# A change to a kernel

A Trainium2 kernel in Tile. Each change is traced through the code before it is run; then its result is given, and at the end why.

## The reference

~~~python
import math
import jax, jax.numpy as jnp
from jax import lax
import numpy as np
D_MODEL = 1024
BATCH = 1
SEQ = 512
DEPTH = 1
RET_HEADS = 4
RET_DK = 64
RET_DV = 128
RET_QK = RET_HEADS * RET_DK
RET_V = RET_HEADS * RET_DV
CHUNK = 128
FOX_HEADS = 8
FOX_DH = 64
FOX_W = FOX_HEADS * FOX_DH
Q_BLOCK = 128
D_FF = -(-8 * D_MODEL // (3 * 256)) * 256
ROPE_BASE = 10000.0
EPS = 1e-6
IN_SIZES = (RET_QK, RET_QK, RET_V, RET_V, FOX_W, FOX_W, FOX_W, FOX_HEADS, D_MODEL, D_MODEL)
IN_COLS = sum(IN_SIZES)
kernel_name = "hybrid_retention_fox_gated_block"
def rmsnorm(x, g):
    xf = x.astype(jnp.float32)
    y = xf * lax.rsqrt(jnp.mean(xf * xf, axis=-1, keepdims=True) + EPS)
    return (y * g.astype(jnp.float32)).astype(x.dtype)
def rotary(x, pos):
    half = x.shape[-1] // 2
    inv_freq = 1.0 / (ROPE_BASE ** (jnp.arange(half, dtype=jnp.float32) / half))
    ang = pos[:, None] * inv_freq[None, :]
    cos = jnp.cos(ang)[None, :, None, :]
    sin = jnp.sin(ang)[None, :, None, :]
    xf = x.astype(jnp.float32)
    x1, x2 = xf[..., :half], xf[..., half:]
    return jnp.concatenate([x1 * cos - x2 * sin, x1 * sin + x2 * cos], axis=-1)
def retention_chunkwise(q, k, v):
    B, S, H, dk = q.shape
    dv = v.shape[-1]
    n = S // CHUNK
    log_g = jnp.log1p(-(2.0 ** (-5.0 - jnp.arange(H, dtype=jnp.float32))))
    qc = q.astype(jnp.float32).reshape(B, n, CHUNK, H, dk)
    kc = k.astype(jnp.float32).reshape(B, n, CHUNK, H, dk)
    vc = v.astype(jnp.float32).reshape(B, n, CHUNK, H, dv)
    idx = jnp.arange(CHUNK, dtype=jnp.float32)
    diff = idx[:, None] - idx[None, :]
    decay = jnp.where(diff[None] >= 0, jnp.exp(jnp.maximum(diff, 0.0)[None] * log_g[:, None, None]), 0.0)
    scores = jnp.einsum('bnihd,bnjhd->bnhij', qc, kc) * decay[None, None]
    intra = jnp.einsum('bnhij,bnjhe->bnihe', scores, vc)
    zeta = jnp.exp((CHUNK - 1.0 - idx)[None, :] * log_g[:, None])
    chunk_kv = jnp.einsum('bnjhd,hj,bnjhe->bnhde', kc, zeta, vc)
    g_chunk = jnp.exp(CHUNK * log_g)[:, None, None]
    def step(r_prev, kv):
        return g_chunk * r_prev + kv, r_prev
    r0 = jnp.zeros((B, H, dk, dv), jnp.float32)
    _, states = lax.scan(step, r0, jnp.moveaxis(chunk_kv, 1, 0))
    states = jnp.moveaxis(states, 0, 1)
    xi = jnp.exp((idx + 1.0)[None, :] * log_g[:, None]).T
    inter = jnp.einsum('bnihd,bnhde->bnihe', qc, states) * xi[None, None, :, :, None]
    return (intra + inter).reshape(B, S, H, dv)
def forgetting_attention(q, k, v, log_f):
    B, S, H, d = q.shape
    nb = S // Q_BLOCK
    scale = 1.0 / math.sqrt(d)
    c = jnp.cumsum(log_f, axis=1).transpose(0, 2, 1)
    qh = q.transpose(0, 2, 1, 3)
    kh = k.transpose(0, 2, 1, 3)
    vh = v.transpose(0, 2, 1, 3)
    qb = qh.reshape(B, H, nb, Q_BLOCK, d).transpose(2, 0, 1, 3, 4)
    cb = c.reshape(B, H, nb, Q_BLOCK).transpose(2, 0, 1, 3)
    pos_k = jnp.arange(S)
    def block(args):
        i, q_blk, c_blk = args
        s = jnp.einsum('bhqd,bhkd->bhqk', q_blk, kh).astype(jnp.float32) * scale
        s = s + c_blk[..., None] - c[:, :, None, :]
        pos_q = i * Q_BLOCK + jnp.arange(Q_BLOCK)
        mask = pos_k[None, :] <= pos_q[:, None]
        s = jnp.where(mask[None, None], s, -jnp.inf)
        p = jax.nn.softmax(s, axis=-1)
        return jnp.einsum('bhqk,bhkd->bhqd', p.astype(vh.dtype), vh)
    out = lax.map(block, (jnp.arange(nb), qb, cb))
    return out.transpose(1, 2, 0, 3, 4).reshape(B, H, S, d).transpose(0, 2, 1, 3)
def split_cols(z):
    offs = np.cumsum(np.array(IN_SIZES))[:-1].tolist()
    return jnp.split(z, offs, axis=-1)
def setup_inputs(seed: int = 0) -> dict:
    key = jax.random.key(seed)
    ks = jax.random.split(key, 16)
    f32 = jnp.float32
    nrm = lambda k, shp: jax.random.normal(k, shp, f32)
    L = DEPTH
    return {
        "x": nrm(ks[0], (BATCH, SEQ, D_MODEL)),
        "g_mix": 1.0 + 0.02 * nrm(ks[1], (L, D_MODEL)),
        "w_in": nrm(ks[2], (L, D_MODEL, IN_COLS)) * D_MODEL ** -0.5,
        "b_forget": 1.0 + 0.5 * nrm(ks[3], (L, FOX_HEADS)),
        "g_ret_norm": 1.0 + 0.02 * nrm(ks[4], (L, RET_V)),
        "w_ret_o": nrm(ks[5], (L, RET_V, D_MODEL)) * RET_V ** -0.5,
        "g_fox_q": 1.0 + 0.02 * nrm(ks[6], (L, FOX_DH)),
        "g_fox_k": 1.0 + 0.02 * nrm(ks[7], (L, FOX_DH)),
        "w_fox_o": nrm(ks[8], (L, FOX_W, D_MODEL)) * FOX_W ** -0.5,
        "w_out": nrm(ks[9], (L, D_MODEL, D_MODEL)) * D_MODEL ** -0.5,
        "g_ffn": 1.0 + 0.02 * nrm(ks[10], (L, D_MODEL)),
        "w_gate": nrm(ks[11], (L, D_MODEL, D_FF)) * D_MODEL ** -0.5,
        "w_up": nrm(ks[12], (L, D_MODEL, D_FF)) * D_MODEL ** -0.5,
        "w_down": nrm(ks[13], (L, D_FF, D_MODEL)) * D_FF ** -0.5,
    }
def reference(x, g_mix, w_in, b_forget, g_ret_norm, w_ret_o, g_fox_q, g_fox_k, w_fox_o,
              w_out, g_ffn, w_gate, w_up, w_down):
    B, S, _ = x.shape
    pos = jnp.arange(S, dtype=jnp.float32)
    for l in range(DEPTH):
        h = rmsnorm(x, g_mix[l])
        z = h @ w_in[l]
        q_r, k_r, v_r, gt_r, q_f, k_f, v_f, f_f, a_r, a_f = split_cols(z)
        q_r = rotary(q_r.reshape(B, S, RET_HEADS, RET_DK), pos)
        k_r = rotary(k_r.reshape(B, S, RET_HEADS, RET_DK), pos) * (RET_DK ** -0.5)
        v_r = v_r.reshape(B, S, RET_HEADS, RET_DV)
        o_r = retention_chunkwise(q_r, k_r, v_r)
        mu = jnp.mean(o_r, axis=-1, keepdims=True)
        var = jnp.mean(jnp.square(o_r - mu), axis=-1, keepdims=True)
        o_r = ((o_r - mu) * lax.rsqrt(var + EPS)).reshape(B, S, RET_V) * g_ret_norm[l].astype(jnp.float32)
        o_r = (jax.nn.silu(gt_r.astype(jnp.float32)) * o_r).astype(x.dtype)
        y_r = o_r @ w_ret_o[l]
        q_f = rmsnorm(q_f.reshape(B, S, FOX_HEADS, FOX_DH), g_fox_q[l])
        k_f = rmsnorm(k_f.reshape(B, S, FOX_HEADS, FOX_DH), g_fox_k[l])
        v_f = v_f.reshape(B, S, FOX_HEADS, FOX_DH)
        log_f = jax.nn.log_sigmoid(f_f.astype(jnp.float32) + b_forget[l].astype(jnp.float32))
        o_f = forgetting_attention(q_f, k_f, v_f, log_f).reshape(B, S, FOX_W).astype(x.dtype)
        y_f = o_f @ w_fox_o[l]
        merged = (jax.nn.sigmoid(a_r.astype(jnp.float32)) * y_r.astype(jnp.float32)
                  + jax.nn.sigmoid(a_f.astype(jnp.float32)) * y_f.astype(jnp.float32)).astype(x.dtype)
        x = x + merged @ w_out[l]
        h2 = rmsnorm(x, g_ffn[l])
        ff = (jax.nn.silu(h2 @ w_gate[l]) * (h2 @ w_up[l])) @ w_down[l]
        x = x + ff
    return x
_drawn_inputs = setup_inputs
def setup_inputs(seed=0):
    import zlib
    import numpy as np
    out = dict(_drawn_inputs(seed))
    spreads = {}
    factors = {'g_mix': 3.226, 'g_ret_norm': 8.0, 'g_fox_q': 8.0, 'g_fox_k': 8.0, 'g_ffn': 11.645}
    for name, (base, spread) in spreads.items():
        noise = np.random.default_rng([zlib.crc32(name.encode()), seed]).standard_normal(out[name].shape)
        drawn = base * np.exp(spread * noise) if base else spread * noise
        out[name] = __import__('jax').numpy.asarray(drawn.astype(out[name].dtype))
    for name, factor in factors.items():
        out[name] = (out[name] * factor).astype(out[name].dtype)
    return out
~~~

## The kernel

This version passes the check below. Lines that stand in the diff are not repeated here, as marked.

~~~python
import math
from contextlib import ExitStack
import numpy as np
import concourse.bass as bass
import concourse.tile as tile
from concourse import mybir
from concourse._compat import with_exitstack
F32 = mybir.dt.float32
F32R = mybir.dt.float32r
I32 = mybir.dt.int32
BF16 = mybir.dt.bfloat16
AF = mybir.ActivationFunctionType
ALU = mybir.AluOpType
AX = mybir.AxisListType
P = 128
D = 1024
S = 512
NT = S // P
# ... lines 19 to 25 stand in the diff
NEG = -1e30
C_ID = 0
C_GMIX = C_ID + P
C_GFFN = C_GMIX + NK
# ... lines 30 to 37 stand in the diff
C_EARLY = C_MASK + P
C_COS = 0
# ... lines 40 to 48 stand in the diff
    act, mm = nc.scalar.activation, nc.tensor.matmul
    def f32(ap):
        return ap.bitcast(F32)
    cst = tc.alloc_tile_pool(name="cst", bufs=1, side="left")
    wp = tc.alloc_tile_pool(name="wp", bufs=1, side="left")
# ... lines 54 to 59 stand in the diff
    ps = tc.alloc_tile_pool(name="ps", bufs=2, space=PS)
    def bank(tag):
        return ps.tile([P, 512], F32, name=tag, tag=tag, bufs=2)
    ce = cst.tile([P, C_EARLY], F32, name="ce")
    nc.scalar.dma_start(out=ce, in_=c_early)
    ident = ce[:, C_ID:C_ID + P]
    def rsqrt(dst, ss, inv_n, shape, nm):
        v = sm.tile(shape, F32, name=nm + "v", tag=nm + "v")
        yi = sm.tile(shape, I32, name=nm + "y", tag=nm + "y")
        a = sm.tile(shape, F32, name=nm + "a", tag=nm + "a")
        y = yi.bitcast(F32)
        ts(out=v, in0=ss, scalar1=inv_n, scalar2=EPS, op0=ALU.mult, op1=ALU.add)
        ts(out=yi, in0=v.bitcast(I32), scalar1=1, scalar2=None, op0=ALU.logical_shift_right)
        ts(out=yi, in0=yi, scalar1=-1.0, scalar2=float(0x5F3759DF), op0=ALU.mult, op1=ALU.add)
        for i in range(3):
            stt(out=a, in0=y, scalar=-0.5, in1=y, op0=ALU.mult, op1=ALU.mult)
            tt(out=a, in0=a, in1=v, op=ALU.mult)
# ... lines 77 to 88 stand in the diff
        else:
            w = width // len(gain)
            for i, g in enumerate(gain):
                sl = slice(i * w, (i + 1) * w)
                act(out=h[:, sl], in_=raw[:, sl], func=AF.Copy, scale=g)
                stt(out=l[:, sl], in0=raw[:, sl], scalar=g, in1=f32(h)[:, sl], op0=ALU.mult, op1=ALU.subtract)
        return h, l
    def split_w(src, width=1024, gain=None):
        return split_raw(load_w(src, width), width, gain)
    def gmix(k):
        return ce[:, C_GMIX + k:C_GMIX + k + 1]
    def gffn(k):
        return ce[:, C_GFFN + k:C_GFFN + k + 1]
    def three(o, sh, sl, mh, ml, first, last):
        mm(o, lhsT=sh, rhs=mh, start=first, stop=False)
        mm(o, lhsT=sh, rhs=ml, start=False, stop=False)
        mm(o, lhsT=sl, rhs=mh, start=False, stop=last)
    def split_ps(src, h, l):
        nc.scalar.copy(out=h, in_=src)
        tt(out=l, in0=src, in1=f32(h), op=ALU.subtract)
    xh = hp.tile([P, NK, S], F32R, name="xh")
    xl = hp.tile([P, NK, S], F32R, name="xl")
    ss1 = cst.tile([P, NT], F32, name="ss1")
    rstd1 = cst.tile([P, NT], F32, name="rstd1")
    xts = [rtok.tile([P, 2, D], F32, name="xt", tag=f"rtok{t2}") for t2 in range(2)]
    xts = [xts[t // 2][:, t % 2, :] for t in range(NT)]
    def load_x(t):
        nc.sync.dma_start(out=xts[t], in_=x[t * P:(t + 1) * P, :])
    def turn_x(t):
        for half in range(2):
            pt = bank(("tp", "sc")[half])
            for j in range(4):
                k = half * 4 + j
                nc.tensor.transpose(out=pt[:, j * P:(j + 1) * P], in_=xts[t][:, k * P:(k + 1) * P], identity=ident)
            ptv = pt.rearrange("p (j q) -> p j q", j=4)
            split_ps(ptv, xh[:, half * 4:half * 4 + 4, t * P:(t + 1) * P], xl[:, half * 4:half * 4 + 4, t * P:(t + 1) * P])
    def stat_x(t):
        junk = ftok.tile([P, D], BF16, name="junk", tag="sq", bufs=1)
        act(out=junk, in_=xts[t], func=AF.Square, accum_out=ss1[:, t:t + 1])
        rsqrt(rstd1[:, t:t + 1], ss1[:, t:t + 1], 1.0 / D, [P, 1], "n1")
    load_x(0)
    raws = [load_w(w_tok[2, u]) for u in range(2)]
    load_x(1)
    raws += [load_w(w_tok[2, 2])]
    load_x(2)
    load_x(3)
    turn_x(0)
    first_units = [split_raw(r, 1024, [gmix(2 * u), gmix(2 * u + 1)]) for u, r in enumerate(raws)]
    first_units.append(split_w(w_tok[2, 3], 1024, [gmix(6), gmix(7)]))
    stat_x(0)
    for t in range(1, NT):
        turn_x(t)
# ... lines 141 to 155 stand in the diff
        for t in range(NT):
            rb = sm.tile([P, P], F32, name="rb", tag="rb")
            ts(out=rb, in0=ones, scalar1=r[:, t:t + 1], scalar2=None, op0=ALU.mult)
            nc.tensor.transpose(out=pb[:, t * P:(t + 1) * P], in_=rb, identity=ident)
        nc.scalar.copy(out=dst, in_=pb)
    def tok_group(src, evac, cuts=((0, 512),), us=None):
        width = 2 * cuts[-1][1]
        if us is None:
            us = [split_w(src[u], width, [gmix(2 * u), gmix(2 * u + 1)]) for u in range(4)]
        us = [(h[:, :width].rearrange("p (k c) -> p k c", k=2), l[:, :width].rearrange("p (k c) -> p k c", k=2)) for h, l in us]
        for t in range(NT):
            tq = slice(t * P, (t + 1) * P)
            accs = []
            for a, b in cuts:
                acc = bank("acc")
                for k in range(NK):
                    h, l = us[k // 2]
                    three(acc[:, :b - a], xh[:, k, tq], xl[:, k, tq], h[:, k % 2, a:b], l[:, k % 2, a:b], k == 0, k == NK - 1)
                accs.append(acc)
            evac(t, accs)
    def evac_to(dst, func):
        def f(t, accs):
            act(out=dst[:, t, :], in_=accs[0], func=func, scale=rstd1[:, t:t + 1])
        return f
    rz = rtok.tile([P, NT, 512], F32, name="rz", tag="rz")
    vr = rtok.tile([P, NT, 512], F32, name="vr", tag="rtok0")
    gs = rtok.tile([P, NT, 512], F32, name="gs", tag="rtok1")
    tok_group(None, evac_to(rz, AF.Copy), us=first_units)
    tok_group(w_tok[3], evac_to(vr, AF.Copy))
    tok_group(w_tok[4], evac_to(gs, AF.Silu))
    orh = orp.tile([P, RH, S], F32R, name="orh")
    orl = orp.tile([P, RH, S], F32R, name="orl")
# ... lines 188 to 194 stand in the diff
        z5 = rz[:, t, :].rearrange("p (a h s d) -> p a h s d", a=2, h=RH, s=2)
        z1, z2 = z5[:, :, :, 0, :], z5[:, :, :, 1, :]
        c = cosv[:, t].broadcast_to([P, 2, RH, 32])
        s = sinv[:, t].broadcast_to([P, 2, RH, 32])
        rot = rwk.tile([P, 512], F32, name="rot", tag="rot")
        r5 = rot.rearrange("p (a h s d) -> p a h s d", a=2, h=RH, s=2)
        ta = rwk.tile([P, 2, RH, 32], F32, name="ta", tag="ta", bufs=1)
        tb = rwk.tile([P, 2, RH, 32], F32, name="tb", tag="tb", bufs=1)
        gp.tensor_tensor(out=ta, in0=z1, in1=c, op=ALU.mult)
        gp.tensor_tensor(out=tb, in0=z2, in1=s, op=ALU.mult)
        gp.tensor_tensor(out=r5[:, :, :, 0, :], in0=ta, in1=tb, op=ALU.subtract)
        td = rwk.tile([P, 2, RH, 32], F32, name="td", tag="ta", bufs=1)
        tcc = rwk.tile([P, 2, RH, 32], F32, name="tcc", tag="tb", bufs=1)
# ... lines 208 to 228 stand in the diff
            rows = slice(e * 64, (e + 1) * 64)
            sp = bank("sc")
            for a in range(2):
                mm(sp[:, a * P:(a + 1) * P], lhsT=rT[rows, 2 + a, :], rhs=rT[rows, a, :], start=True, stop=True)
            tt(out=sT[:, e * 256:(e + 1) * 256], in0=sp[:, 0:256], in1=dec[:, e * 256:(e + 1) * 256], op=ALU.mult)
            o[e] = bank("av")
            for a in range(2):
                h = 2 * a + e
                os = slice(a * P, (a + 1) * P)
                mm(o[e][:, os], lhsT=sT[:, (2 * e + a) * P:(2 * e + a + 1) * P], rhs=vr[:, t, h * P:(h + 1) * P], start=True, stop=t == 0)
                if t:
                    mm(o[e][:, os], lhsT=rT[rows, 4 + a, :], rhs=st[rows, a, :], start=False, stop=True)
        o = [o[h % 2][:, (h // 2) * P:(h // 2 + 1) * P] for h in range(RH)]
        if t < NT - 1:
            kv = bank("tp")
            for h in range(RH):
                rows = slice((h % 2) * 64, (h % 2 + 1) * 64)
                mm(kv[rows, (h // 2) * P:(h // 2 + 1) * P], lhsT=kz[:, h * RDK:(h + 1) * RDK], rhs=vr[:, t, h * P:(h + 1) * P], start=True, stop=True)
            sn = rwk.tile([P, 2, P], F32, name="sn", tag="sn")
            if t == 0:
                nc.vector.tensor_copy(out=sn, in_=kv[:, 0:256].rearrange("p (a e) -> p a e", a=2))
            else:
                for a in range(2):
                    stt(out=sn[:, a, :], in0=st[:, a, :], scalar=ce[:, C_GCH + a:C_GCH + a + 1], in1=kv[:, a * P:(a + 1) * P], op0=ALU.mult, op1=ALU.add)
            st = sn
        mv = sm.tile([P, RH, 2], F32, name="mv", tag="mv")
        bs = sm.tile([P, RH, 6], F32, name="bs", tag="bs")
        r4 = sm.tile([P, RH], F32, name="r4", tag="r4")
        for h in range(RH):
            nc.vector.bn_stats(out=bs[:, h, :], in_=o[h])
            nc.vector.bn_aggr(out=mv[:, h, :], in_=bs[:, h, :])
        rsqrt(r4, mv[:, :, 1], 1.0, [P, RH], "n4")
        og = rwk.tile([P, 512], F32, name="og", tag="og", bufs=1)
        for h in range(RH):
            hs = slice(h * P, (h + 1) * P)
            ts(out=og[:, hs], in0=o[h], scalar1=mv[:, h, 0:1], scalar2=r4[:, h:h + 1], op0=ALU.subtract, op1=ALU.mult)
        tt(out=og, in0=og, in1=gs[:, t, :], op=ALU.mult)
        pt = bank("tp")
        for h in range(RH):
            nc.tensor.transpose(out=pt[:, h * P:(h + 1) * P], in_=og[:, h * P:(h + 1) * P], identity=ident)
# ... lines 269 to 284 stand in the diff
    lff = lf.rearrange("p t h -> p (t h)")
    stt(out=fa, in0=fzf, scalar=-1.0, in1=fzf, op0=ALU.mult, op1=ALU.max)
    act(out=fa, in_=fa, func=AF.Exp, scale=-1.0)
    act(out=fa, in_=fa, func=AF.Ln, bias=1.0)
    stt(out=lff, in0=fzf, scalar=0.0, in1=fa, op0=ALU.min, op1=ALU.subtract)
    cps = bank("tp")
    for t in range(NT):
# ... lines 292 to 367 stand in the diff
            hv, lv = (v[:, :1024].rearrange("p (k c) -> p k c", k=4) for v in (h, l))
            for k in range(4):
                fs = slice(m2 * P, (m2 + 1) * P)
                three(acc, hv[:, k, fs], lv[:, k, fs], mh[:, kk, :], ml[:, kk, :], kk == 0, kk == nk - 1)
                kk += 1
    sig = {}
    def gates(mp):
        for g in range(2):
            us = [split_w(w_a[g, mp, u], 1024, [gmix(4 * u + i) for i in range(4)]) for u in range(2)]
# ... lines 377 to 394 stand in the diff
        for m2 in range(2):
            m = 2 * mp + m2
            ar = bank("sc")
            feat(ur, orh, orl, 4, m2, ar)
            af = bank("av")
            feat(uf, ofh, ofl, 4, m2, af)
            s0, s1 = sig[0, m], sig[1, m]
            act(out=s0, in_=s0, func=AF.Sigmoid)
            act(out=s1, in_=s1, func=AF.Sigmoid)
            tt(out=s0, in0=ar, in1=s0, op=ALU.mult)
            tt(out=s1, in0=af, in1=s1, op=ALU.mult)
            tt(out=s0, in0=s0, in1=s1, op=ALU.add)
            nc.scalar.copy(out=mgh[:, m, :], in_=s0)
            tt(out=mgl[:, m, :], in0=s0, in1=f32(mgh)[:, m, :], op=ALU.subtract)
    sgp.release()
    ofp.release()
    orp.release()
    xp = tc.alloc_tile_pool(name="xp", bufs=1, side="right")
    xgh = xp.tile([P, NK, S], F32R, name="xgh")
    xgl = xp.tile([P, NK, S], F32R, name="xgl")
    x1 = xp.tile([P, NT, D], F32, name="x1")
    r2 = xp.tile([P, S], F32, name="r2")
    ss2 = xp.tile([P, NT], F32, name="ss2")
    rstd2 = xp.tile([P, NT], F32, name="rstd2")
    for mp in range(4):
        us = [split_w(w_o[mp, u]) for u in range(2)]
        for m2 in range(2):
            m = 2 * mp + m2
            acc = bank(("acc", "av")[m2])
            feat(us, mgh, mgl, NK, m2, acc)
            xn = xp.tile([P, S], F32, name="xn", tag="xn", bufs=2)
            tt(out=xn, in0=acc, in1=f32(xl)[:, m, :], op=ALU.add)
            tt(out=xn, in0=xn, in1=f32(xh)[:, m, :], op=ALU.add)
            act(out=xgh[:, m, :], in_=xn, func=AF.Copy, scale=gffn(m))
            stt(out=xgl[:, m, :], in0=xn, scalar=gffn(m), in1=f32(xgh)[:, m, :], op0=ALU.mult, op1=ALU.subtract)
            pt = bank("tp")
            for t in range(NT):
                nc.tensor.transpose(out=pt[:, t * P:(t + 1) * P], in_=xn[:, t * P:(t + 1) * P], identity=ident)
            nc.scalar.copy(out=x1[:, :, m * P:(m + 1) * P], in_=pt.rearrange("p (t f) -> p t f", t=NT))
    for t in range(NT):
        junk = xp.tile([P, D], BF16, name="junk2", tag="junk2", bufs=1)
        act(out=junk, in_=x1[:, t, :], func=AF.Square, accum_out=ss2[:, t:t + 1])
    rsqrt(rstd2, ss2, 1.0 / D, [P, NT], "n2")
    broadcast_cols(rstd2, r2)
    mgp.release()
    hp.release()
    fp = tc.alloc_tile_pool(name="fp", bufs=1, side="left")
    pf = fp.tile([P, NF, S], F32, name="pf")
    turn = 0
    for fp2 in range(NF // 2):
        gts = []
        us = [split_w(w_gu[0, fp2, u]) for u in range(2)]
        for m2 in range(2):
            acc = bank(("acc", "sc", "av")[turn % 3])
            turn += 1
            feat(us, xgh, xgl, NK, m2, acc)
            gt = fp.tile([P, S], F32, name="gt", tag="fa", bufs=5)
            tt(out=gt, in0=acc, in1=r2, op=ALU.mult)
            act(out=gt, in_=gt, func=AF.Silu)
            gts.append(gt)
        us = [split_w(w_gu[1, fp2, u]) for u in range(2)]
        for m2 in range(2):
            acc = bank(("acc", "sc", "av")[turn % 3])
            turn += 1
            feat(us, xgh, xgl, NK, m2, acc)
            up = fp.tile([P, S], F32, name="up", tag="fb", bufs=5)
            tt(out=up, in0=acc, in1=r2, op=ALU.mult)
            nc.gpsimd.tensor_tensor(out=pf[:, 2 * fp2 + m2, :], in0=up, in1=gts[m2], op=ALU.mult)
    accs = [bank(("tp", "acc", "sc", "av")[b // 2]) for b in range(8)]
    TAIL = 4
    parts = []
    def down(k, b):
        t, c = b // 2, b % 2
        h, l, ph, pl = parts[k]
        three(accs[b], ph[:, t * P:(t + 1) * P], pl[:, t * P:(t + 1) * P], h[:, c * 512:(c + 1) * 512], l[:, c * 512:(c + 1) * 512], k == 0, k == NF - 1)
    for k in range(NF):
        h, l = split_w(w_dn[k])
        ph = fp.tile([P, S], F32R, name="ph", tag="fa", bufs=5)
        pl = fp.tile([P, S], F32R, name="pl", tag="fb", bufs=5)
        nc.scalar.copy(out=ph, in_=pf[:, k, :])
        tt(out=pl, in0=pf[:, k, :], in1=f32(ph), op=ALU.subtract)
        parts.append((h, l, ph, pl))
        if k < NF - TAIL:
            for b in range(8):
                down(k, b)
    for b in range(8):
        for k in range(NF - TAIL, NF):
            down(k, b)
        t, c = b // 2, b % 2
        cs = slice(c * 512, (c + 1) * 512)
        ot = fp.tile([P, 512], F32, name="ot", tag="fa", bufs=5)
        tt(out=ot, in0=accs[b], in1=x1[:, t, cs], op=ALU.add)
        nc.sync.dma_start(out=out[t * P:(t + 1) * P, cs], in_=ot)
# ... lines 488 to 493 stand in the diff
    f = np.float32
    half = RDK // 2
    inv = (f(1.0) / (f(10000.0) ** (np.arange(half, dtype=f) / f(half)))).astype(f)
    ang = (np.arange(S, dtype=f)[:, None] * inv[None, :]).astype(f).astype(np.float64)
    lg = np.log1p(-(2.0 ** (-5.0 - np.arange(RH)))).astype(f)
    idx = np.arange(P, dtype=f)
    ex = lambda a: np.exp(a.astype(f).astype(np.float64)).astype(f)
    def rope(a):
        a = a.astype(f).reshape(NT, P, half).transpose(1, 0, 2)
# ... lines 503 to 509 stand in the diff
    tri = np.triu(np.ones((P, P), f))
    mask = np.where(idx[None, :] <= idx[:, None], 0, NEG).astype(f)
    return {
        "ident": np.eye(P, dtype=f), "xi": xi, "zeta": zeta, "gch": gchp, "tri": tri, "mask": mask,
        "cos": rope(np.cos(ang)), "sin": rope(np.sin(ang)), "dec": np.concatenate([dec[0], dec[2], dec[1], dec[3]], 1),
    }
_CONST = _constants()
_OUTS = [((S, D), "float32")]
# ... lines 518 to 541 stand in the diff
        "w_gu": np.stack([fm(a["w_gate"][0]), fm(a["w_up"][0])]),
        "w_dn": a["w_down"][0].reshape(NF, P, D),
    }
    return {k: np.ascontiguousarray(v) for k, v in r.items()}
def kernel(**inputs):
    import concourse.bacc as _bacc
    from concourse.bass_utils import run_bass_kernel_spmd as _run
    nc = _bacc.Bacc("TRN2", target_bir_lowering=False, num_devices=1)
    arrays, args = {}, []
    for name, v in _layout(inputs).items():
        arrays[f"in_{name}_dram"] = v
        args.append(nc.dram_tensor(f"in_{name}_dram", v.shape, mybir.dt.from_np(v.dtype), kind="ExternalInput").ap())
    for i, (shape, dtype) in enumerate(_OUTS):
        args.append(nc.dram_tensor(f"out_{i}_dram", shape, mybir.dt.from_np(np.dtype(dtype)), kind="ExternalOutput").ap())
    with tile.TileContext(nc) as tc:
        block_kernel(tc, *args)
    r = _run(nc, [arrays], core_ids=[0])
    return r.results[0]["out_0_dram"].reshape(1, S, D)
~~~

## The check

Each version is built for the chip and then run in the instruction-level simulator with its race detector on. The run must end, and the outputs must be finite and agree with the reference within bounds. A version can fail by a data race, a semaphore race, a deadlock, NaN or inf, wrong values, a read of memory that it has not written, or a refusal by the build. The simulator fills memory that was never written with NaN and refuses most reads of bytes that still belong to an earlier tile. Tile gives a tile its slot at its first write; tiles of one tag take their slots in the order in which the code first writes them, while other ready work may be reordered; a deadlock over slots is found when the kernel is built. The race detector takes semaphore waits and drains, with what follows from them, as order. Queue order serves between TensorE's matmuls and transposes, except in the row-tile case below; on another engine it does not order a compute instruction's write after an earlier compute instruction's read, whatever the distance. It also counts as data races, when nothing orders them, two engines on one PSUM bank and 32-partition quadrant, reads included; two matmuls from different row tiles of one tiling mode into one bank and quadrant; and two Pool instructions in which different Q7 cores both read or both write the same 16 partitions, the cores being counted from each operand's start partition. A wait on an engine's compute instruction covers its earlier compute instructions. Most reads of SBUF or PSUM bytes last written under another tensor's name are refused, padding included.

## Change 1, to the kernel above

~~~diff
--- before.py
+++ after.py
@@ -19,7 +19,7 @@
 NK = D // P
 RH, RDK, RDV = 4, 64, 128
 FH, FD = 8, 64
-FA = FD + 2
+CB = (0, 128, 384, 768, 1280)
 DFF = 2816
 NF = DFF // P
 EPS = 1e-6
@@ -30,8 +30,7 @@
 C_BF = C_GFFN + NK
 C_GQ = C_BF + FH
 C_GK = C_GQ + 1
-C_XI = C_GK + 1
-C_ZETA = C_XI + RH
+C_ZETA = C_GK + 1
 C_GCH = C_ZETA + RH
 C_TRI = C_GCH + 2
 C_MASK = C_TRI + P
@@ -40,9 +39,10 @@
 C_SIN = C_COS + NT * 2 * 32
 C_DEC = C_SIN + NT * 2 * 32
 C_GRET = C_DEC + RH * P
-C_LATE = C_GRET + RH * RDV
+C_XI = C_GRET + RH * RDV
+C_LATE = C_XI + 2 * P
 @with_exitstack
-def block_kernel(ctx: ExitStack, tc, x, c_early, c_late, w_vf, w_tok, w_a, w_y, w_o, w_gu, w_dn, out):
+def block_kernel(ctx: ExitStack, tc, x, c_early, c_late, w_qf, w_tok, w_a, w_y, w_o, w_gu, w_dn, out):
     nc = tc.nc
     PS = bass.MemoryType.PSUM
     tt, ts, stt = nc.vector.tensor_tensor, nc.vector.tensor_scalar, nc.vector.scalar_tensor_tensor
@@ -54,6 +54,7 @@
     hp = tc.alloc_tile_pool(name="hp", bufs=1, side="left")
     ftok = tc.alloc_tile_pool(name="ftok", bufs=1, side="left")
     rtok = tc.alloc_tile_pool(name="rtok", bufs=1, side="left")
+    drp = tc.alloc_tile_pool(name="drp", bufs=1, space=bass.MemoryType.DRAM)
     rwk = tc.alloc_tile_pool(name="rwk", bufs=2, side="left")
     sm = ctx.enter_context(tc.tile_pool(name="sm", bufs=2, side="right"))
     orp = tc.alloc_tile_pool(name="orp", bufs=1, side="right")
@@ -77,12 +78,12 @@
             stt(out=dst if i == 2 else y, in0=a, scalar=1.5, in1=y, op0=ALU.add, op1=ALU.mult)
     WU = 1040
     def load_w(src, width=1024):
-        raw = wp.tile([P, WU], F32, name="raw", tag="raw", bufs=3)
+        raw = wp.tile([P, WU], F32, name="raw", tag="raw", bufs=2)
         nc.sync.dma_start(out=raw[:, :width], in_=src)
         return raw
     def split_raw(raw, width=1024, gain=None):
-        h = wp.tile([P, WU], F32R, name="wh", tag="wh", bufs=6)
-        l = wp.tile([P, WU], F32R, name="wl", tag="wl", bufs=6)
+        h = wp.tile([P, WU], F32R, name="wh", tag="wh", bufs=5)
+        l = wp.tile([P, WU], F32R, name="wl", tag="wl", bufs=5)
         if gain is None:
             nc.scalar.copy(out=h[:, :width], in_=raw[:, :width])
             tt(out=l[:, :width], in0=raw[:, :width], in1=f32(h)[:, :width], op=ALU.subtract)
@@ -141,15 +142,11 @@
         stat_x(t)
     cl = rtok.tile([P, C_LATE], F32, name="cl")
     nc.scalar.dma_start(out=cl, in_=c_late)
-    identb = cst.tile([P, P], BF16, name="identb")
-    maskb = cst.tile([P, P], BF16, name="maskb")
     ones = cst.tile([P, P], F32, name="ones")
-    nc.gpsimd.tensor_copy(out=identb, in_=ident)
-    nc.gpsimd.tensor_copy(out=maskb, in_=ce[:, C_MASK:C_MASK + P])
     nc.gpsimd.memset(ones, 1.0)
+    mask = ce[:, C_MASK:C_MASK + P]
     gq = cst.tile([P, 1], F32, name="gq")
-    nc.gpsimd.tensor_copy(out=gq, in_=ce[:, C_GQ:C_GQ + 1])
-    nc.gpsimd.tensor_scalar_mul(gq[0:FD], gq[0:FD], FD ** -0.5)
+    nc.gpsimd.tensor_scalar_mul(gq, ce[:, C_GQ:C_GQ + 1], FD ** -0.5)
     gk = ce[:, C_GK:C_GK + 1]
     def broadcast_cols(r, dst):
         pb = bank("tp")
@@ -188,7 +185,8 @@
     cosv = cl[:, C_COS:C_SIN].rearrange("p (t a o d) -> p t a o d", t=NT, a=2, o=1)
     sinv = cl[:, C_SIN:C_DEC].rearrange("p (t a o d) -> p t a o d", t=NT, a=2, o=1)
     dec = cl[:, C_DEC:C_GRET]
-    gret = cl[:, C_GRET:C_LATE]
+    gret = cl[:, C_GRET:C_XI]
+    xiT = cl[:, C_XI:C_LATE].rearrange("p (a q) -> p a q", a=2)
     st = None
     for t in range(NT):
         gp = nc.gpsimd
@@ -208,21 +206,16 @@
         gp.tensor_tensor(out=tcc, in0=z1, in1=s, op=ALU.mult)
         gp.tensor_tensor(out=td, in0=z2, in1=c, op=ALU.mult)
         gp.tensor_tensor(out=r5[:, :, :, 1, :], in0=tcc, in1=td, op=ALU.add)
-        qx = rwk.tile([P, 256], F32, name="qx", tag="qx")
         kz = rwk.tile([P, 256], F32, name="kz", tag="kz")
-        for dst, src, o in ((qx, rot[:, 0:256], C_XI), (kz, rot[:, 256:512], C_ZETA)):
-            gp.tensor_tensor(out=dst.rearrange("p (h d) -> p h d", h=RH), in0=src.rearrange("p (h d) -> p h d", h=RH),
-                             in1=ce[:, o:o + RH].rearrange("p (h o) -> p h o", o=1).broadcast_to([P, RH, RDK]), op=ALU.mult)
+        gp.tensor_tensor(out=kz.rearrange("p (h d) -> p h d", h=RH), in0=rot[:, 256:512].rearrange("p (h d) -> p h d", h=RH),
+                         in1=ce[:, C_ZETA:C_ZETA + RH].rearrange("p (h o) -> p h o", o=1).broadcast_to([P, RH, RDK]), op=ALU.mult)
         gp.tensor_tensor(out=gs[:, t, :], in0=gs[:, t, :], in1=gret, op=ALU.mult)
         rT = rwk.tile([P, 6, P], F32, name="rT", tag="rT")
         pt = bank("tp")
         for j in range(4):
             nc.tensor.transpose(out=pt[:, j * P:(j + 1) * P], in_=rot[:, j * P:(j + 1) * P], identity=ident)
         nc.scalar.copy(out=rT[:, 0:4, :], in_=pt.rearrange("p (j q) -> p j q", j=4))
-        pt = bank("tp")
-        for j in range(2):
-            nc.tensor.transpose(out=pt[:, j * P:(j + 1) * P], in_=qx[:, j * P:(j + 1) * P], identity=ident)
-        nc.vector.tensor_copy(out=rT[:, 4:6, :], in_=pt[:, 0:256].rearrange("p (j q) -> p j q", j=2))
+        tt(out=rT[:, 4:6, :], in0=rT[:, 0:2, :], in1=xiT, op=ALU.mult)
         sT = rwk.tile([P, 512], F32, name="sT", tag="sT")
         o = [None, None]
         for e in range(2):
@@ -269,16 +262,29 @@
         tq = slice(t * P, (t + 1) * P)
         split_ps(pt.rearrange("p (h q) -> p h q", h=RH), orh[:, :, tq], orl[:, :, tq])
     vf = ftok.tile([P, NT, FH * FD], F32, name="vf")
+    qf = ftok.tile([P, NT, FH * FD], F32, name="qf")
+    kf = ftok.tile([P, NT, FH * FD], F32, name="kf")
     fz = ftok.tile([P, NT, FH], F32, name="fz")
-    def evac_vf(t, accs):
+    def norm_heads(z):
+        sq = ftok.tile([P, 512], F32, name="sq", tag="sq", bufs=1)
+        act(out=sq, in_=z, func=AF.Square)
+        s8 = sm.tile([P, FH], F32, name="s8", tag="s8")
+        r8 = sm.tile([P, FH], F32, name="r8", tag="r8")
+        nc.vector.tensor_reduce(out=s8, in_=sq.rearrange("p (h d) -> p h d", h=FH), axis=AX.X, op=ALU.add)
+        rsqrt(r8, s8, 1.0 / FD, [P, FH], "n8")
+        z3 = z.rearrange("p (h d) -> p h d", h=FH)
+        nc.gpsimd.tensor_tensor(out=z3, in0=z3, in1=r8.rearrange("p (h o) -> p h o", o=1).broadcast_to([P, FH, FD]), op=ALU.mult)
+    def evac_qf(t, accs):
         a, b = accs
         sc = rstd1[:, t:t + 1]
-        act(out=vf[:, t, 0:260], in_=a[:, 0:260], func=AF.Copy, scale=sc)
-        act(out=vf[:, t, 260:512], in_=b[:, 0:252], func=AF.Copy, scale=sc)
-        stt(out=fz[:, t, :], in0=b[:, 252:260], scalar=sc, in1=ce[:, C_BF:C_BF + FH], op0=ALU.mult, op1=ALU.add)
-    tok_group(w_vf, evac_vf, ((0, 260), (260, 520)))
-    qf = ftok.tile([P, NT, FH, FA], F32, name="qf")
-    kf = ftok.tile([P, NT, FH, FA], F32, name="kf")
+        act(out=qf[:, t, 0:256], in_=a[:, 0:256], func=AF.Copy, scale=sc)
+        act(out=qf[:, t, 256:512], in_=b[:, 0:256], func=AF.Copy, scale=sc)
+        stt(out=fz[:, t, :], in0=b[:, 256:264], scalar=sc, in1=ce[:, C_BF:C_BF + FH], op0=ALU.mult, op1=ALU.add)
+        norm_heads(qf[:, t, :])
+    def evac_kf(t, accs):
+        act(out=kf[:, t, :], in_=accs[0], func=AF.Copy, scale=rstd1[:, t:t + 1])
+        norm_heads(kf[:, t, :])
+    tok_group(w_qf, evac_qf, ((0, 256), (256, 520)))
     fzf = fz.rearrange("p t h -> p (t h)")
     fa = ftok.tile([P, NT * FH], F32, name="fa")
     lf = ftok.tile([P, NT, FH], F32, name="lf")
@@ -292,76 +298,95 @@
         for j in range(t + 1):
             lhs = ce[:, C_TRI:C_TRI + P] if j == t else ones
             mm(cps[:, t * FH:(t + 1) * FH], lhsT=lhs, rhs=lf[:, j, :], start=j == 0, stop=j == t)
-    cv = cps[:, 0:NT * FH].rearrange("p (t h) -> p t h", t=NT)
-    nc.vector.tensor_copy(out=qf[:, :, :, FD], in_=cv)
-    nc.vector.tensor_scalar_mul(kf[:, :, :, FD + 1], cv, -1.0)
-    nc.gpsimd.memset(qf[:, :, :, FD + 1], 1.0)
-    nc.gpsimd.memset(kf[:, :, :, FD], 1.0)
-    def evac_qk(dst):
-        def f(t, accs):
-            acc, sc = accs[0], rstd1[:, t:t + 1]
-            z = dst[:, t, :, 0:FD]
-            sq = ftok.tile([P, 512], F32, name="sq", tag="sq", bufs=1)
-            act(out=z, in_=acc.rearrange("p (h d) -> p h d", h=FH), func=AF.Copy, scale=sc)
-            act(out=sq, in_=acc, func=AF.Square, scale=sc)
-            s8 = sm.tile([P, FH], F32, name="s8", tag="s8")
-            r8 = sm.tile([P, FH], F32, name="r8", tag="r8")
-            nc.vector.tensor_reduce(out=s8, in_=sq.rearrange("p (h d) -> p h d", h=FH), axis=AX.X, op=ALU.add)
-            rsqrt(r8, s8, 1.0 / FD, [P, FH], "n8")
-            nc.gpsimd.tensor_tensor(out=z, in0=z, in1=r8.rearrange("p (h o) -> p h o", o=1).broadcast_to([P, FH, FD]), op=ALU.mult)
-        return f
-    tok_group(w_tok[0], evac_qk(qf))
-    tok_group(w_tok[1], evac_qk(kf))
+    cs = ftok.tile([P, NT, FH], F32, name="cs")
+    nc.vector.tensor_copy(out=cs, in_=cps[:, 0:NT * FH].rearrange("p (t h) -> p t h", t=NT))
+    pc = bank("tp")
+    for t in range(NT):
+        nc.tensor.transpose(out=pc[0:FH, t * P:(t + 1) * P], in_=cs[:, t, :], identity=ident)
+    cT = ftok.tile([FH, S], F32, name="cT")
+    nc.vector.tensor_copy(out=cT, in_=pc[0:FH, :])
+    cd = drp.tile([FH, S], F32, name="cd")
+    nc.sync.dma_start(out=cd, in_=cT)
+    tok_group(w_tok[1], evac_kf)
     rwk.release()
     rtok.release()
     fwk = tc.alloc_tile_pool(name="fwk", bufs=2, side="left")
     ofp = tc.alloc_tile_pool(name="ofp", bufs=1, side="right")
     sgp = tc.alloc_tile_pool(name="sgp", bufs=1, side="right")
     r1 = sgp.tile([P, S], F32, name="r1")
-    broadcast_cols(rstd1, r1)
     ofh = ofp.tile([P, 4, S], F32R, name="ofh")
     ofl = ofp.tile([P, 4, S], F32R, name="ofl")
-    op = None
-    for h in range(FH):
-        qT = fwk.tile([FA, S], F32, name="qT", tag="qT", bufs=2)
-        kT = fwk.tile([FA, S], F32, name="kT", tag="kT", bufs=2)
-        for dst, src, g in ((kT, kf, gk), (qT, qf, gq)):
-            pt = bank("tp")
-            for t in range(NT):
-                nc.tensor.transpose(out=pt[0:FA, t * P:(t + 1) * P], in_=src[:, t, h, :], identity=ident)
-            ts(out=dst, in0=pt[0:FA, :], scalar1=g[0:FA], scalar2=None, op0=ALU.mult)
+    def fox_bias(h):
+        cb = fwk.tile([P, CB[-1]], F32, name="cb", tag="cb", bufs=2)
+        for i in range(NT):
+            nc.sync.dma_start(out=cb[:, CB[i]:CB[i + 1]], in_=cd[h:h + 1, :(i + 1) * P].broadcast_to([P, (i + 1) * P]))
+        for i in range(NT):
+            d = slice(CB[i + 1] - P, CB[i + 1])
+            nc.gpsimd.tensor_tensor(out=cb[:, d], in0=cb[:, d], in1=mask, op=ALU.add)
+        return cb
+    def fox_scores(a):
+        tq = [fwk.tile([P, S], F32R, name="tq", tag=f"tq{e}", bufs=1) for e in range(2)]
+        tk = [fwk.tile([P, S], F32R, name="tk", tag=f"tk{e}", bufs=1) for e in range(2)]
+        kl = fwk.tile([P, S], F32R, name="kl", tag="kl", bufs=1)
+        ra, rb = slice(0, FD), slice(FD, P)
+        pk = bank("tp")
+        for t in range(NT):
+            nc.tensor.transpose(out=pk[:, t * P:(t + 1) * P], in_=kf[:, t, a * P:(a + 1) * P], identity=ident)
+        pq = bank("tp")
+        for t in range(NT):
+            nc.tensor.transpose(out=pq[:, t * P:(t + 1) * P], in_=qf[:, t, a * P:(a + 1) * P], identity=ident)
+        for e, (r, o) in enumerate(((ra, rb), (rb, ra))):
+            act(out=tk[e][r], in_=pk[r], func=AF.Copy, scale=gk[r])
+            act(out=tq[e][r], in_=pq[r], func=AF.Copy, scale=gq[r])
+            act(out=tk[e][o], in_=pk[r], func=AF.Copy, scale=gk[r])
+            stt(out=kl[r], in0=pk[r], scalar=gk[r], in1=f32(tk[e])[r], op0=ALU.mult, op1=ALU.subtract)
+            stt(out=tq[e][o], in0=pq[r], scalar=gq[r], in1=f32(tq[e])[r], op0=ALU.mult, op1=ALU.subtract)
+        pTs = []
+        for e, r in enumerate((ra, rb)):
+            cb = fox_bias(2 * a + e)
+            pT = fwk.tile([P, 5 * 384], F32, name="pT", tag="pT", bufs=3)
+            pTs.append(pT)
+            for i in range(NT):
+                n = (i + 1) * P
+                m = max(n, 256)
+                qs = slice(i * P, n)
+                sc = bank("sc")
+                mm(sc[:, :m], lhsT=tq[e][:, qs], rhs=tk[e][:, :m], start=True, stop=False)
+                mm(sc[:, :m], lhsT=tq[e][r, qs], rhs=kl[r, :m], start=False, stop=True)
+                pr = fwk.tile([P, S], F32, name="pr", tag="pr", bufs=3)
+                nm = sm.tile([P, 1], F32, name="nm", tag="nm", bufs=4)
+                rs = sm.tile([P, 1], F32, name="rs", tag="rs", bufs=4)
+                ri = sm.tile([P, 1], F32, name="ri", tag="ri", bufs=4)
+                nc.vector.tensor_tensor_reduce(out=pr[:, :n], in0=cb[:, CB[i]:CB[i + 1]], in1=sc[:, :n], scale=-1.0, scalar=3e38,
+                                               op0=ALU.add, op1=ALU.min, accum_out=nm)
+                act(out=pr[:, :n], in_=pr[:, :n], func=AF.Exp, scale=-1.0, bias=nm, accum_out=rs)
+                nc.vector.reciprocal(out=ri, in_=rs)
+                ts(out=pr[:, :n], in0=pr[:, :n], scalar1=ri, scalar2=None, op0=ALU.mult)
+                pt = bank("tp")
+                for j in range(i + 1):
+                    nc.tensor.transpose(out=pt[:, j * P:(j + 1) * P], in_=pr[:, j * P:(j + 1) * P], identity=ident)
+                dst = pT_block(pT, i)
+                src = pt[:, :n].rearrange("p (j q) -> p j q", j=i + 1)
+                if i == 3:
+                    nc.vector.tensor_copy(out=dst, in_=src)
+                else:
+                    nc.scalar.copy(out=dst, in_=src)
+        return pTs
+    def pT_block(pT, i):
+        return pT[:, i * P:i * P + (i + 1) * 384].rearrange("p (j c) -> p j c", c=384)[:, :, 0:P]
+    def fox_values(a, pTs):
         av = bank("av")
-        rs = sm.tile([P, NT], F32, name="rs", tag="rs")
-        for i in range(NT):
-            n = (i + 1) * P
-            sc = bank("sc")
-            mm(sc[:, :n], lhsT=qT[:, i * P:n], rhs=kT[:, :n], start=True, stop=False)
-            mm(sc[:, i * P:n], lhsT=identb, rhs=maskb, start=False, stop=True)
-            nm = sm.tile([P, 1], F32, name="nm", tag="nm", bufs=4)
-            nc.vector.tensor_reduce(out=nm, in_=sc[:, :n], axis=AX.X, op=ALU.max, negate=True)
-            pr = fwk.tile([P, S], F32, name="pr", tag="pr", bufs=3)
-            act(out=pr[:, :n], in_=sc[:, :n], func=AF.Exp, bias=nm, accum_out=rs[:, i:i + 1])
-            pt = bank("tp")
-            for j in range(i + 1):
-                nc.tensor.transpose(out=pt[:, j * P:(j + 1) * P], in_=pr[:, j * P:(j + 1) * P], identity=ident)
-            pT = fwk.tile([P, S], F32, name="pT", tag="pT", bufs=3)
-            if i % 2:
-                nc.scalar.copy(out=pT[:, :n], in_=pt[:, :n])
-            else:
-                nc.vector.tensor_copy(out=pT[:, :n], in_=pt[:, :n])
-            for j in range(i + 1):
-                mm(av[:, i * FD:(i + 1) * FD], lhsT=pT[:, j * P:(j + 1) * P], rhs=vf[:, j, h * FD:(h + 1) * FD], start=j == 0, stop=j == i)
-        ri = sm.tile([P, NT], F32, name="ri", tag="ri")
-        nc.vector.reciprocal(out=ri, in_=rs)
-        if h % 2 == 0:
-            op = fwk.tile([P, NT, P], F32, name="op", tag="op", bufs=2)
-        tt(out=op[:, :, (h % 2) * FD:(h % 2 + 1) * FD], in0=av[:, 0:NT * FD].rearrange("p (t d) -> p t d", t=NT),
-           in1=ri.rearrange("p (t o) -> p t o", o=1).broadcast_to([P, NT, FD]), op=ALU.mult)
-        if h % 2:
-            pt = bank("tp")
-            for t in range(NT):
-                nc.tensor.transpose(out=pt[:, t * P:(t + 1) * P], in_=op[:, t, :], identity=ident)
-            split_ps(pt, ofh[:, h // 2, :], ofl[:, h // 2, :])
+        for j in range(NT):
+            for e in range(2):
+                mm(av[e * FD:(e + 1) * FD, j * P:], lhsT=vf[:, j, (2 * a + e) * FD:(2 * a + e + 1) * FD],
+                   rhs=pTs[e][:, j * 512:j * 384 + 512], start=j == 0, stop=j == NT - 1)
+        split_ps(av, ofh[:, a, :], ofl[:, a, :])
+    pTs = fox_scores(0)
+    tok_group(w_tok[0], evac_to(vf, AF.Copy))
+    broadcast_cols(rstd1, r1)
+    fox_values(0, pTs)
+    for a in range(1, 4):
+        fox_values(a, fox_scores(a))
     def feat(src_units, mh, ml, nk, m2, acc):
         kk = 0
         for h, l in src_units:
@@ -377,18 +402,17 @@
             for m2 in range(2):
                 acc = bank("acc")
                 feat(us, xh, xl, NK, m2, acc)
-                sg = sgp.tile([P, S], F32, name="sg", tag="sg", bufs=8)
+                sg = sgp.tile([P, S], F32, name="sg", tag="sg", bufs=5)
                 tt(out=sg, in0=acc, in1=r1, op=ALU.mult)
                 sig[g, 2 * mp + m2] = sg
     gates(0)
-    gates(1)
     fwk.release()
     ftok.release()
     mgp = tc.alloc_tile_pool(name="mgp", bufs=1, side="left")
     mgh = mgp.tile([P, NK, S], F32R, name="mgh")
     mgl = mgp.tile([P, NK, S], F32R, name="mgl")
     for mp in range(4):
-        if mp > 1:
+        if mp > 0:
             gates(mp)
         ur = [split_w(w_y[0, mp])]
         uf = [split_w(w_y[1, mp])]
@@ -488,6 +512,7 @@
     fp.release()
     xp.release()
     ps.release()
+    drp.release()
     wp.release()
     cst.release()
 def _constants():
@@ -503,7 +528,7 @@
         return np.stack([a, a * f(RDK ** -0.5)], 2).reshape(P, NT * 2 * half)
     diff = idx[None, :] - idx[:, None]
     dec = [np.where(diff >= 0, ex(np.maximum(diff, 0) * lg[h]), 0).astype(f) for h in range(RH)]
-    xi = np.stack([ex((idx + f(1)) * lg[h]) for h in range(RH)], 1)
+    xi = np.stack([np.concatenate([np.tile(ex((idx + f(1)) * lg[2 * a + e]), (RDK, 1)) for e in range(2)]) for a in range(2)], 1).reshape(P, 2 * P)
     zeta = np.stack([ex((f(P - 1) - idx) * lg[h]) for h in range(RH)], 1)
     gch = ex(f(P) * lg)
     gchp = np.stack([np.repeat(gch[2 * a:2 * a + 2], 64) for a in range(2)], 1)
@@ -518,24 +543,21 @@
 def _layout(i):
     a = {k: np.asarray(v) for k, v in i.items()}
     f = np.float32
-    one = np.ones((2, 1), f)
-    pad = np.zeros((P - FA, 1), f)
     early = np.concatenate([
         _CONST["ident"], a["g_mix"][0].reshape(NK, P).T, a["g_ffn"][0].reshape(NK, P).T,
         np.broadcast_to(a["b_forget"][0], (P, FH)),
-        np.concatenate([a["g_fox_q"][0][:, None], one, pad]), np.concatenate([a["g_fox_k"][0][:, None], one, pad]),
-        _CONST["xi"], _CONST["zeta"], _CONST["gch"], _CONST["tri"], _CONST["mask"]], 1)
-    late = np.concatenate([_CONST["cos"], _CONST["sin"], _CONST["dec"], np.broadcast_to(a["g_ret_norm"][0], (P, RH * RDV))], 1)
+        np.tile(a["g_fox_q"][0], 2)[:, None], np.tile(a["g_fox_k"][0], 2)[:, None], _CONST["zeta"], _CONST["gch"], _CONST["tri"], _CONST["mask"]], 1)
+    late = np.concatenate([_CONST["cos"], _CONST["sin"], _CONST["dec"], np.broadcast_to(a["g_ret_norm"][0], (P, RH * RDV)), _CONST["xi"]], 1)
     w = a["w_in"][0]
-    def tok(c0, c1):
-        return w[:, c0:c1].reshape(4, 2, P, c1 - c0).transpose(0, 2, 1, 3).reshape(4, P, -1)
+    def tok(m):
+        return m.reshape(4, 2, P, m.shape[1]).transpose(0, 2, 1, 3).reshape(4, P, -1)
     def fm(m):
         k, n = m.shape
         return m.reshape(k // 512, 4, P, n // 256, 256).transpose(3, 0, 2, 1, 4).reshape(n // 256, k // 512, P, 1024)
     r = {
         "x": a["x"][0], "c_early": early, "c_late": late,
-        "w_vf": tok(2560, 3080),
-        "w_tok": np.stack([tok(1536, 2048), tok(2048, 2560), tok(0, 512), tok(512, 1024), tok(1024, 1536)]),
+        "w_qf": tok(np.concatenate([w[:, 1536:2048], w[:, 3072:3080]], 1)),
+        "w_tok": np.stack([tok(w[:, c:c + 512]) for c in (2560, 2048, 0, 512, 1024)]),
         "w_a": np.stack([fm(w[:, 3080:4104]), fm(w[:, 4104:5128])]),
         "w_y": np.stack([fm(a["w_ret_o"][0])[:, 0], fm(a["w_fox_o"][0])[:, 0]]),
         "w_o": fm(a["w_out"][0]),
~~~

### Trace

1. Hunks in order.
- Constants: `CB` replaces `FA`; `C_XI` moves from `ce` to `cl` and widens to 256 columns.
- Pools: DRAM pool `drp`; `raw` goes from 3 to 2 slots, `wh` and `wl` from 6 to 5.
- Setup: `identb` and `maskb` go; `mask` is a view of `ce`; `gq` covers 128 partitions.
- Retention: `qx` goes; `rT[:, 4:6]` becomes a product with `xiT`.
- Projections: `w_qf` gives q and the forget column; k comes from `w_tok[1]`, v from `w_tok[0]`.
- Forget sums: `cps` to `cs`, `pc`, `cT`, DRAM `cd`.
- Attention: `cb`, `tq`, `tk`, `kl`, `pT`, and a `tensor_tensor_reduce`.
- Gates: `sg` from 8 to 5 slots, `gates(1)` moved. Host layout follows.

2. Can two `raw` slots block the start? The sync queue holds x0, raw0, raw1, x1, raw2, x2, x3. raw2 needs raw0 released by `split_raw(r, ...)`, which needs `ce` and raw0 only; `turn_x(0)`, written before it, needs x0. Nothing on that path needs x2 or x3, so raw2 is released.

3. Five `wh` slots: `tok_group` holds four units, so the next group's second waits for an old unit's matmuls, already written earlier. In the tail, k = 18 to 21 hold four `parts`. `sg`: `gates(0)` takes four; `gates(1)` takes the fifth and then the slots that mp = 0 has finished with in code order. No cycle forms.

4. `xi` for a has partitions 0-63 from head 2a and 64-127 from head 2a+1. `rT[:, 0:2]` holds q transposed with the same layout, since `rot[:, 0:256]` is q. The product gives q·xi at `rT[rows, 4 + a, :]`, matching the state term.

5. Columns: q_f starts at 1536, k_f at 2048, v_f at 2560, f_f at 3072. `w_qf` has 520 columns; the cuts give 256 and 264, so `b[:, 256:264]` is f_f. `width` is 1040, equal to `WU`. `w_tok` entries 0 to 4 are v_f, k_f, q_r with k_r, v_r, gate, as consumed.

6. Space at the attention stage, in bytes per partition, small tiles counted at 32.
- Left: `cst` 2272, `wp` 12·4160 = 49920, `hp` 32768, `ftok` 2048 + 24576 + 512 + 2048 = 29184, `fwk` 10240 + 4096 + 4096 + 2048 + 23040 + 6144 = 49664. Sum 163808.
- Right: `sm` about 2624, `orp` 16384, `ofp` 16384, `sgp` 12288. Sum 47680.
- Total 211488 against about 208 KiB, or about 212,800, the usable size the Trainium skill gives on its SBUF page. It fits by about 1,300 under that padding.

7. `pT`: block (i, j) goes to column 128i + 384j. For j = 0 the read is 0:512, blocks i = 0..3. For j = 1 it is 512:896, i = 1..3. For j = 3 it is 1536:1664, block (3, 3). Everything read was written; the view for i = 3 ends at 1920, the tile's width. Three slots: pair 1 takes the third and then one that `fox_values(0, pTs)` has released.

8. `av`: head e writes partitions 64e to 64e+63. At j = 0 the start flag covers 512 columns of those two quadrants only; later j add to columns from 128j. The Trainium skill's PSUM page makes the clear go by bank and written quadrants, so the interleaved heads do not disturb each other.

9. Scores: `tq[e]` holds q high on rows r and q low on rows o; `tk[e]` holds k high on both halves. The first matmul gives qh·kh + ql·kh, the second adds qh·kl on rows r. With i = 0, m = 256 reads written columns of `tk` and `kl`. Is a bank shared by row tiles 0 and 64? The bank is reused only after the DVE read of its old tile, which waited for the old matmuls. Each `stt` has one PSUM input, and its SBUF input and scalar start on the same quadrant.

10. `cd`: written from `cT`, then row h is broadcast to 128 partitions. The columns read, up to 512, are all written, and Tile tracks the DRAM tile. Its dependency covers the load.

11. What sign does `cb` carry? `stt(out=lff, in0=fzf, scalar=0.0, in1=fa, op0=ALU.min, op1=ALU.subtract)` gives min(f, 0) − ln(1 + e^−|f|), which is log_f, negative. `tri` is upper triangular, so `cps` is +c. `tensor_copy(out=cs, ...)`, the transpose, the copy to `cT` and the DMA change no sign. `fox_bias` adds `mask`, which is 0 or −1e30. So cb = c_k + mask.

12. The removed code negated: `tensor_scalar_mul(kf[:, :, :, FD + 1], cv, -1.0)`. The reference needs s − c_k, c_q dropping out of the softmax. Does the reduce supply the minus? With (cb + sc)·(−1), pr = −(sc + c_k + mask). Masked entries are +1e30, nm = min(pr), and `func=AF.Exp, scale=-1.0, bias=nm` gives exp(sc + c_k + mask − max). The mask comes out right; c_k has the wrong sign.

13. Could another placement of `scale` rescue it? With −cb + sc, the masked entries become +1e30 and the final exp takes −(sc − c_k), inverted. With cb − sc, the masked entries are −1e30, the min picks them, and masked keys win the softmax. `mask` and +c_k enter with one sign, whereas correct use needs opposite ones. No reading is right.

14. Size: f has a spread near 3 around 1, so log_f averages several tenths or more in magnitude and c falls to hundreds below zero over 512 tokens. With +c_k the weight sits on the earliest keys instead of the latest. The exponent after the maximum is at most 0, so values stay finite. `ofh`, the fox branch and the output change grossly.

15. Weighing: slots, space, PSUM use and first reads closed on printed lines. The narrowest is the margin of about 1,300 bytes. The missing negation acts on every schedule, so the forecast is a run that ends with finite but wrong outputs.

Verdict before the run: it gives wrong values (chance of passing: 4 in 100).

### Result

The version gave wrong values.

~~~text
output 0 (1, 512, 1024): relative error 3.266e-01 (under 2e-2 is asked for); farthest at (0, 123, 775): -168.23512268066406 for -1.6629385948181152
~~~

## Trying a fix

Steps 11 and 12 found it: `cs` carries +c_k through `cT` and `cd`, so every head weighs keys wrongly, which fits 3.266e-01 and the finite -168.23512268066406 for -1.6629385948181152. Negating at `cs` leaves `mask` alone, mending all blocks and the clash of step 13.

~~~diff
--- before.py
+++ after.py
@@ -300,5 +300,5 @@
             mm(cps[:, t * FH:(t + 1) * FH], lhsT=lhs, rhs=lf[:, j, :], start=j == 0, stop=j == t)
     cs = ftok.tile([P, NT, FH], F32, name="cs")
-    nc.vector.tensor_copy(out=cs, in_=cps[:, 0:NT * FH].rearrange("p (t h) -> p t h", t=NT))
+    nc.vector.tensor_scalar_mul(cs, cps[:, 0:NT * FH].rearrange("p (t h) -> p t h", t=NT), -1.0)
     pc = bank("tp")
     for t in range(NT):
~~~

`cb` becomes mask - c_k, the reduce yields -(sc - c_k + mask), and the exponential restores the reference softmax. The removed code used the same negating call on the same PSUM view, and engine, tiles, space and dependencies stay as they were. The remaining risk is a second numerical slip inside the fox branch that the wrong sign hid; the head layout, `pT` blocks and split products recount cleanly. Chance of passing: 92 in 100.

The patched version passed the check.

The pass confirms that the sign of c_k was the fault and that no second slip in the fox branch puts the outputs out of bounds. The patched version was not run on a chip. The patch cures the fault: it adds no instruction and no order, and gives up no part of the change. Negating in the copy from `pc` to `cT` would serve as well.

## Why change 1 failed

The deciding rule is the reference's `- c[:, :, None, :]`: the key's sum must be subtracted, while c_q cancels within a row. Before the change, `nc.vector.tensor_scalar_mul(kf[:, :, :, FD + 1], cv, -1.0)` supplied that minus, against a column of ones in `qf`. A chip would be harmed too, because the same instructions compute the same wrong sign.

The trace in hindsight. The forecast was right. Step 12 decided it: it matched the removed multiplication by −1.0 against the new chain, with the sign of c from step 11. Step 12 took the order of the scale inside `tensor_tensor_reduce` as an assumption; the patched version, in which only the sign of `cs` changed, supports it. That pass also settles, for the simulator and the build, the doubts of steps 2 to 10, since apart from that sign those lines are the same there. Recounted, the space total is 211488 bytes, about 1,300 below about 212,800, and the `pT` reads for j = 1 and j = 3 are 512:896 and 1536:1664.

To carry over. When a bias moves out of augmented matmul columns into a separate added tile, list each constant factor in the removed lines, such as a multiplication by −1.0, and follow the term's sign through copy, load, reduce and exponent to the reference's formula.
